# A change to a kernel

A Trainium2 kernel in Tile for eight cores. Each change is traced through the code before it is run; then its result is given, and at the end why.

## The inputs

From the reference program:

~~~python
D_MODEL = 1024
BATCH = 1
SEQ = 2048
DEPTH = 1
MIX_WIDTH = D_MODEL
FOURIER_WIDTH = MIX_WIDTH // 2
FOURIER_GROUPS = 8
FOURIER_GROUP_DIM = FOURIER_WIDTH // FOURIER_GROUPS
HYENA_WIDTH = MIX_WIDTH - FOURIER_WIDTH
HYENA_ORDER = 2
SHORT_CONV = 3
POS_BANDS = 16
POS_EMB_DIM = 1 + 2 * POS_BANDS
FILTER_HIDDEN = 64
FILTER_INNER_LAYERS = 2
N_DIRECTIONS = 2
IN_WIDTH = FOURIER_WIDTH + (HYENA_ORDER + 1) * HYENA_WIDTH
D_FF = 4 * D_MODEL
DECAY_TARGET = 1e-2
FAST_DECAY_PCT = 0.3
SLOW_DECAY_PCT = 1.5
MAX_DECAY = math.log(DECAY_TARGET) / FAST_DECAY_PCT
MIN_DECAY = math.log(DECAY_TARGET) / SLOW_DECAY_PCT
EPS = 1e-5
kernel_name = 'hybrid_fnet_hyena_parallel_block'
_drawn_inputs = setup_float32
def setup_float32(seed: int = 0) -> dict:
    key = jax.random.key(0)
    ks = jax.random.split(key, 20)
    f32 = jnp.float32
    def nrm(k, shape, scale):
        return jax.random.normal(k, shape, f32) * scale
    def gain(k, shape):
        return 1.0 + 0.02 * jax.random.normal(k, shape, f32)
    return {
        'x': jax.random.normal(ks[0], (BATCH, SEQ, D_MODEL), f32),
        'g_mix': gain(ks[1], (DEPTH, D_MODEL)),
        'w_in': nrm(ks[2], (DEPTH, D_MODEL, IN_WIDTH), D_MODEL ** -0.5),
        'conv_w': nrm(ks[3], (DEPTH, SHORT_CONV, (HYENA_ORDER + 1) * HYENA_WIDTH), SHORT_CONV ** -0.5),
        'conv_b': nrm(ks[4], (DEPTH, (HYENA_ORDER + 1) * HYENA_WIDTH), 0.01),
        'filt_w0': nrm(ks[5], (DEPTH, POS_EMB_DIM, FILTER_HIDDEN), POS_EMB_DIM ** -0.5),
        'filt_b0': nrm(ks[6], (DEPTH, FILTER_HIDDEN), 0.1),
        'filt_w_inner': nrm(ks[7], (DEPTH, FILTER_INNER_LAYERS, FILTER_HIDDEN, FILTER_HIDDEN), FILTER_HIDDEN ** -0.5),
        'filt_b_inner': nrm(ks[8], (DEPTH, FILTER_INNER_LAYERS, FILTER_HIDDEN), 0.1),
        'filt_freq': gain(ks[9], (DEPTH, FILTER_HIDDEN)),
        'filt_w_out': nrm(ks[10], (DEPTH, FILTER_HIDDEN, HYENA_ORDER * N_DIRECTIONS * HYENA_WIDTH), FILTER_HIDDEN ** -0.5),
        'long_d': nrm(ks[11], (DEPTH, HYENA_ORDER, HYENA_WIDTH), 0.1),
        'g_fourier': gain(ks[12], (DEPTH, FOURIER_WIDTH)),
        'g_hyena': gain(ks[13], (DEPTH, HYENA_WIDTH)),
        'w_out': nrm(ks[14], (DEPTH, MIX_WIDTH, D_MODEL), MIX_WIDTH ** -0.5),
        'g_mlp': gain(ks[15], (DEPTH, D_MODEL)),
        'w_fc1': nrm(ks[16], (DEPTH, D_MODEL, D_FF), D_MODEL ** -0.5),
        'w_fc2': nrm(ks[17], (DEPTH, D_FF, D_MODEL), D_FF ** -0.5),
        'g_final': gain(ks[18], (D_MODEL,)),
    }
def setup_float32(seed=0):
    import zlib
    import numpy as np
    out = dict(_drawn_inputs(seed))
    spreads = {}
    factors = {'g_fourier': 5.386, 'g_hyena': 5.459, 'g_mlp': 3.789, 'g_final': 2.909}
    for name, (base, spread) in spreads.items():
        noise = np.random.default_rng([zlib.crc32(name.encode()), seed]).standard_normal(out[name].shape)
        drawn = base * np.exp(spread * noise) if base else spread * noise
        out[name] = __import__('jax').numpy.asarray(drawn.astype(out[name].dtype))
    for name, factor in factors.items():
        out[name] = (out[name] * factor).astype(out[name].dtype)
    return out
def setup_inputs():
    return {k: jnp.asarray(v).astype(jnp.bfloat16) for k, v in setup_float32(0).items()}
~~~

## The kernel

This version passes the check below.

~~~python
import math
import numpy as np
import concourse.bass as bass
from concourse import mybir
BF = mybir.dt.bfloat16
F16 = mybir.dt.float16
F32 = mybir.dt.float32
ACTF = mybir.ActivationFunctionType
ALU = mybir.AluOpType
GROUPS = [list(range(8))]
CORES = ("core_a", "core_b", "hbm")
MAGIC = 12582912.0
EPS = 1e-5
WARM = 9
def input_shard_spec():
    return {
        "x": (None, CORES, None),
        "long_d": (None, None, CORES),
    }
def _block8(m):
    out = np.zeros((16, 8, 16, 8), np.float64)
    for c in range(8):
        out[:, c, :, c] = m
    return out.reshape(128, 128)
def _tables():
    n1 = np.arange(128)
    n2 = np.arange(16)
    k1 = np.arange(128)
    kk = k1 + 0.5
    ri = lambda z: np.concatenate([z.real, z.imag], axis=1)
    E = np.exp(-2j * np.pi * np.outer(n1, kk) / 256)
    Er = -np.exp(-2j * np.pi * np.outer(255 - n1, kk) / 256)
    tw = np.repeat(np.exp(-2j * np.pi * np.outer(n2, kk) / 4096), 8, axis=0)
    f16 = np.exp(-2j * np.pi * np.outer(n2, n2) / 16)
    C, S = _block8(f16.real), _block8(-f16.imag)
    G = 2.0**-5
    E2 = np.exp(-2j * np.pi * np.outer(n1, k1) / 128)
    tw2 = np.repeat(np.exp(-2j * np.pi * np.outer(n2, k1) / 2048), 8, axis=0)
    def two(a, b, za=None, zb=None):
        a, b = a.copy(), b.copy().reshape(128, 16, 8)[:, :, ::-1].reshape(128, 128)
        rows = np.arange(128) % 8 == 0
        if za:
            a[rows] = 0
        if zb:
            b[rows] = 0
        return np.concatenate([a, b], axis=1)
    gen = [two(C, C), two(S, S), two(C, -C), two(-S, S)]
    spec = [two(C, C, zb=1), two(S, S, zb=1)]
    a, b = two(C, C, za=1), two(C, -C)
    rows = (np.arange(128) % 8 == 0)[:, None]
    cspr, cspi = two(-S, S).copy(), two(C, -C).copy()
    lo = np.arange(256)[None, :] < 128
    cspr = np.where(rows, np.where(lo, 0.0, two(C, C)), cspr)
    cspi = np.where(rows, np.where(lo, 0.0, two(S, S)), cspi)
    spec += [cspi, cspr]
    cols = [ri(E), ri(Er), tw.real, tw.imag, C, S, -S,
            np.concatenate([C, S], 1) * G, np.concatenate([-S, C], 1) * G,
            ri(E2), tw2.real, tw2.imag, *gen, *spec]
    names = ["E", "Er", "twr", "twi", "C", "S", "mS", "Ya", "Yb", "E2", "t2r", "t2i",
             "g0", "g1", "g2", "g3", "s0", "s1", "s2", "s3"]
    offs, o = {}, 0
    for n, c in zip(names, cols):
        offs[n] = (o, c.shape[1])
        o += c.shape[1]
    cA = np.concatenate(cols, axis=1).astype(np.float16)
    en = []
    for s in range(16):
        z = np.exp(2j * np.pi * np.outer(kk, 16 * n1 + s) / 4096) * 2.0**-6
        en += [z.real, -z.imag]
    eN = np.concatenate(en, axis=1).astype(np.float16)
    m = np.arange(64)
    D = np.zeros((64, 64))
    for s in range(64):
        D[:, s] = np.cos(2 * np.pi * m * s / 64) if s <= 32 else np.sin(2 * np.pi * m * (s - 32) / 64)
    D /= math.sqrt(2048 * 64)
    l = 2048
    pos = np.arange(l, dtype=np.float32)
    t = pos / np.float32(l - 1)
    bands = np.linspace(1e-4, 15, 16, dtype=np.float32)
    ang = (np.float32(2.0 * np.pi) * pos / np.float32(l))[:, None] * bands[None, :]
    z = np.concatenate([t[:, None], np.cos(ang), -np.sin(ang)], axis=-1)
    zt = np.zeros((128, 8, 128), np.float32)
    zz = z.reshape(128, 16, 33)
    for h in range(2):
        zt[64 * h:64 * h + 33] = zz[:, 8 * h:8 * h + 8, :].transpose(2, 1, 0)
    zt = zt.reshape(128, 1024).astype(np.float16)
    dmin, dmax = math.log(1e-2) / 1.5, math.log(1e-2) / 0.3
    delta = np.abs(np.linspace(dmin, dmax, 512)).reshape(8, 64)
    jf = 16 * n1[:, None] + n2[None, :]
    jb = np.where(n2[None, :] == 0, 16 * (n1[:, None] + 1), 16 * n1[:, None] + 16 - n2[None, :])
    dec = np.stack([np.exp(-(j / 2047.0)[None, :, :, None] * delta[:, None, None, :]) for j in (jf, jb)], axis=2)
    dec = dec.reshape(8, 128, 2, 16, 8, 8).transpose(0, 1, 2, 4, 3, 5).reshape(8, 128, 2 * 1024).astype(np.float16)
    oc = np.arange(128)
    sel = (oc[:, None] % 8 == oc[None, :] % 8).astype(np.float32)
    f32s = sel
    return cA, offs, eN, D.astype(np.float32), zt, dec, f32s
def _ap(base, off, dims):
    return bass.AP(base.tensor, base.offset + off, [list(base.ap[0])] + [list(d) for d in dims])
def kernel(tc, ins, outs):
    import ml_dtypes
    nc = tc.nc
    V, A, G, T, SY = nc.vector, nc.scalar, nc.gpsimd, nc.tensor, nc.sync
    out = outs[0]
    cA_np, offs, eN_np, D_np, zt_np, dec_np, sel_np = _tables()
    idn_np = np.zeros((128, 320), np.float32)
    idn_np[:, :128] = np.eye(128)
    idn_np[:64, 128:192] = D_np
    idn_np[:, 192:320] = sel_np
    idn_np = idn_np.astype(ml_dtypes.bfloat16)
    NA = cA_np.shape[1]
    NA1 = offs["Ya"][0]
    d_cA = nc.inline_tensor(cA_np, name="c_a")
    d_eN = nc.inline_tensor(eN_np, name="c_en")
    d_id = nc.inline_tensor(idn_np, name="c_id")
    d_zt = nc.inline_tensor(zt_np, name="c_zt")
    d_dec = nc.inline_tensor(dec_np, name="c_dec")
    with tc.sbuf_pool(name="pers", bufs=1) as PP, tc.psum_pool(name="ps", bufs=4) as PS:
        def bank(name, tag, dt=F32, n=512):
            return PS.tile([128, n], dt, name=name, tag={"c":"a"}.get(tag, tag), bufs={"a": 3, "b": 5, "c": 3}[tag])
        x = PP.tile([128, 2, 1024], BF, name="x")
        yT = PP.tile([128, 8, 2, 128], BF, name="yT")
        xT = PP.tile([128, 8, 2, 128], BF, name="xT", tag="hT")
        ident = PP.tile([128, 320], BF, name="ident")
        gv = PP.tile([128, 3, 8], BF, name="gv")
        gvf = PP.tile([128, 3, 8], F32, name="gvf")
        st = PP.tile([128, 40], F32, name="st")
        wout = PP.tile([128, 8, 1024], BF, name="wout", tag="w16")
        x1 = PP.tile([128, 2, 1024], F32, name="x1")
        big = lambda n: PP.tile([128, 8192], BF, name=n, tag="w1", bufs=4)
        mhalf = PP.tile([128, 16], F32, name="mhalf")
        gate = PP.tile([1, 64], BF, name="gate")
        G.memset(mhalf[:], -0.5)
        epst = PP.tile([128, 1], F32, name="epst")
        G.memset(epst[:], EPS)
        A.activation(st[:, 39:40], mhalf[:, 0:1], ACTF.Sin)
        def rstd(dst, src, n):
            G.tensor_scalar(out=dst, in0=src, scalar1=1.0 / n, scalar2=EPS, op0=ALU.mult, op1=ALU.add)
            G.tensor_tensor(out=dst, in0=dst, in1=mhalf[:, 0:dst.shape[-1]], op=ALU.pow)
        def rstd_act(dst, src, n):
            A.activation(dst, src, ACTF.Sqrt, scale=1.0 / n, bias=epst[:, 0:1])
            V.reciprocal(out=dst, in_=dst)
        FPC = tc.sbuf_pool(name="front", bufs=1)
        FP = FPC.__enter__()
        cA = FP.tile([128, NA], F16, name="cA")
        eN = FP.tile([128, 32, 128], F16, name="eN")
        ct = lambda n: cA[:, offs[n][0]:offs[n][0] + offs[n][1]]
        winA, winB = big("winA"), big("winB")
        e1 = big("e1")
        Hk = [e1[:, 0:2048], e1[:, 2048:4096]]
        dec = e1[:, 4096:6144].bitcast(F16)
        zt = e1[:, 6144:7168].bitcast(F16)
        e2 = big("e2")
        srcs = [e2[:, 0:2048], e2[:, 2048:4096]]
        fu = e2[:, 4096:6144].bitcast(F32)
        fr = e2[:, 6144:8192].bitcast(F32)
        W0 = FP.tile([128, 3, 128], BF, name="W0")
        fb = FP.tile([128, 4], BF, name="fb")
        fbf = FP.tile([128, 8], F32, name="fbf")
        wos = FP.tile([64, 4, 64], BF, name="wos")
        wo = FP.tile([128, 2, 2, 2, 64], BF, name="wo")
        ldv = FP.tile([8, 16], BF, name="ldv")
        ldf = FP.tile([128, 16], F32, name="ldf")
        cwr = FP.tile([128, 256], BF, name="cwr")
        cwf = FP.tile([128, 8], F32, name="cwf")
        brow = FP.tile([128, 256], BF, name="brow")
        ones = FP.tile([128, 128], BF, name="ones")
        f32s = FP.tile([128, 128], F32, name="f32s")
        RT = FP.tile([128, 2, 3, 128], BF, name="RT")
        H = FP.tile([128, 8, 130], F16, name="H")
        H0 = FP.tile([128, 128], F16, name="H0")
        Pt = [FP.tile([128, 2052], BF, name=f"Pt{i}") for i in range(2)]
        wi = ins["w_in"][0]
        xs = FP.tile([128, 2, 1024], BF, name="xs", tag="sq", bufs=2)
        dg = FP.tile([128, 2, 128], F16, name="dg")
        G.memset(W0[:], 0.0)
        SY.dma_start(out=x[:], in_=ins["x"][0].rearrange("(p two) d -> p two d", two=2))
        SY.dma_start(out=W0[0:33, 0, 0:64], in_=ins["filt_w0"][0])
        SY.dma_start(out=zt, in_=d_zt[:, :])
        SY.dma_start(out=W0[0:64, 1:3, 0:64], in_=ins["filt_w_inner"][0].rearrange("j a b -> a j b"))
        SY.dma_start(out=fb[0:64, 0:1], in_=ins["filt_b0"][0].unsqueeze(1))
        SY.dma_start(out=fb[0:64, 1:3], in_=ins["filt_b_inner"][0].rearrange("j a -> a j"))
        SY.dma_start(out=fb[0:64, 3:4], in_=ins["filt_freq"][0].unsqueeze(1))
        SY.dma_start(out=ident[:], in_=d_id[:, :])
        SY.dma_start(out=gv[:, 0], in_=ins["g_mix"][0].rearrange("(k p) -> p k", p=128))
        def load_win(win, col):
            for t, c in col:
                for q in range(4):
                    SY.dma_start(out=win[:].rearrange("p (k t c) -> p k t c", k=8, t=2)[:, 2 * q:2 * q + 2, t],
                                 in_=wi[q * 256:(q + 1) * 256, c:c + 512].rearrange("(k p) c -> p k c", p=128))
        load_win(winA, ((1, 1536), (0, 512)))
        SY.dma_start(out=cA[:, 0:NA1], in_=d_cA[:, 0:NA1])
        load_win(winB, ((0, 0), (1, 1024)))
        SY.dma_start(out=cA[:, NA1:NA], in_=d_cA[:, NA1:NA])
        SY.dma_start(out=gv[:, 1], in_=ins["g_mlp"][0].rearrange("(k p) -> p k", p=128))
        SY.dma_start(out=gv[:, 2, 0:4], in_=ins["g_fourier"][0].rearrange("(k p) -> p k", p=128))
        SY.dma_start(out=gv[:, 2, 4:8], in_=ins["g_hyena"][0].rearrange("(k p) -> p k", p=128))
        pid = G.partition_id()
        G.memset(wo[:], 0.0)
        G.memset(brow[:], 0.0)
        G.memset(cwr[:], 0.0)
        own = bass.ds(pid * 64, 64)
        G.dma_start(out=wos[:], in_=ins["filt_w_out"][0].rearrange("a (e c) -> a e c", c=512)[:, :, own])
        cws = ins["conv_w"][0].rearrange("j (t c) -> j t c", t=3)
        cbs = ins["conv_b"].rearrange("o (t c) -> o t c", t=3)
        def rest_pool():
            G.dma_start(out=dec, in_=d_dec[bass.ds(pid, 1)].rearrange("o p f -> (o p) f"))
            G.dma_start(out=cwr[0:3, 0:128].rearrange("j (t c) -> j t c", t=2), in_=cws[:, 0::2, own])
            G.dma_start(out=cwr[0:3, 192:256], in_=cws[:, 1, own])
            G.dma_start(out=brow[0:1, 0:128].rearrange("j (t c) -> j t c", t=2), in_=cbs[:, 0::2, own])
            G.dma_start(out=brow[0:1, 192:256], in_=cbs[:, 1, own])
            G.dma_start(out=ldv[:], in_=ins["long_d"][0].rearrange("o (g c) -> c (o g)", c=8))
            G.memset(ones[:], 1.0)
            G.memset(ldf[:], 0.0)
            G.memset(RT[:, 1], 0.0)
            G.memset(H[:, :, 128:130], 0.0)
            G.memset(H0[:], 0.0)
            for i in range(2):
                G.memset(Pt[i][:, 0:2], 0.0)
                G.memset(Pt[i][:, 2050:2052], 0.0)
        def exchange(dst, src, pat):
            with tc.collective(replica_groups=GROUPS, shared_outs=[dst], sems=1) as cc:
                (recv,) = cc.sems
                inc = cc.remote_dma_broadcast_einops(dst, src, remote_sem=recv, rearrange=pat)
                cc.wait_inc(recv, inc, acquire=[dst])
        def send(i):
            dstP = Pt[i][:, 2:2050].rearrange("p (r f) -> p r f", r=8)
            exchange(dstP, srcs[i].rearrange("p (s f) -> p s f", s=8), "R p S f -> S p R f")
        def mm_in(i, t, j, k, out_):
            c0 = k * 1024 + t * 512 + j * 128
            T.matmul(out_, lhsT=(winA, winB)[i][:, c0:c0 + 128], rhs=xT[:, k].rearrange("p b q -> p (b q)"), start=(k == 0), stop=(k == 7))
        def evac_in(i, t, j, pi, n):
            sv = srcs[i].rearrange("p (s q b) -> p s q b", s=8, b=2)
            for u in range(2):
                s0 = 2 * j + u
                dst = sv[64 * t:64 * t + 64, s0:s0 + 2 * n - 1:2].rearrange("p s q b -> p s b q")
                ps_ = pi[64 * u:64 * u + 64, 0:256 * n].rearrange("p (s b q) -> p s b q", s=n, b=2)
                if u:
                    A.activation(dst, ps_, ACTF.Copy)
                else:
                    V.tensor_copy(dst, ps_)
        def load_after(src, loads):
            first = SY.dma_start(out=gate[0:1, 0:src.shape[-1]], in_=src)
            with tc.issue_after(first.ins):
                loads()
        w1 = []
        def load_w1(q0, q1):
            for q in range(q0, q1):
                w1.append(big(f"w1_{q}"))
                for h in range(2):
                    SY.dma_start(out=w1[q][:, h * 4096:(h + 1) * 4096].rearrange("p (k f) -> p k f", k=4),
                                 in_=ins["w_fc1"][0, h * 512:(h + 1) * 512, q * 1024:(q + 1) * 1024].rearrange("(k p) f -> p k f", p=128))
        H2 = [FP.tile([128, 1024], F16, name=f"H2{j}", tag="h2", bufs=2) for j in range(2)]
        pmt = {}
        def f_mm(j, hh):
            cur = zt if j == 0 else H2[j - 1]
            pmt[hh] = bank("pm", "a")
            T.matmul(pmt[hh][:], lhsT=W0[:, j], rhs=cur[:, hh * 512:(hh + 1) * 512], start=True, stop=True)
        def f_u(j, hh):
            A.activation(fu[:, hh * 512:(hh + 1) * 512], pmt[hh][:], ACTF.Identity, scale=fbf[:, 4:5], bias=fbf[:, 5 + j:6 + j])
        def f_red(hh):
            u = fu[:, hh * 512:(hh + 1) * 512]
            r1 = fr[:, hh * 512:(hh + 1) * 512]
            V.tensor_scalar(out=r1, in0=u, scalar1=MAGIC, scalar2=None, op0=ALU.add)
            V.scalar_tensor_tensor(out=r1, in0=r1, scalar=MAGIC, in1=u, op0=ALU.subtract, op1=ALU.subtract)
        def f_sin(j, hh):
            r1 = fr[:, hh * 512:(hh + 1) * 512]
            if j < 2:
                A.activation(H2[j][:, hh * 512:(hh + 1) * 512], r1, ACTF.Sin, scale=-6.283185)
            else:
                A.activation(H[:, hh * 4:hh * 4 + 4, 0:128], r1.rearrange("p (a b) -> p a b", a=4), ACTF.Sin, scale=-6.283185)
        xtp = {}
        def x_mm(k2):
            pt = xtp[k2] = bank("xtp", "a")
            for k in range(2):
                for b in range(2):
                    c0 = (k2 * 2 + k) * 128
                    T.matmul(pt[:, (k * 2 + b) * 128:(k * 2 + b + 1) * 128], lhsT=x[:, b, c0:c0 + 128], rhs=dg[:, b], start=True, stop=True)
        def x_ev(kk):
            src = xtp[kk // 2][:, (kk % 2) * 256:(kk % 2) * 256 + 256]
            dst = xT[:, kk].rearrange("p b q -> p (b q)")
            if kk % 2:
                A.activation(dst, src, ACTF.Copy, scale=gvf[:, 0, kk:kk + 1])
            else:
                V.tensor_scalar(out=dst, in0=src, scalar1=gvf[:, 0, kk:kk + 1], scalar2=None, op0=ALU.mult)
        wov = [[wo[:, h, d].rearrange("p o c -> p (o c)") for d in range(2)] for h in range(2)]
        pht = {}
        def h_mm(d, qt):
            ph = pht[d, qt] = bank("ph", "b")
            for q in range(4):
                n2 = qt * 4 + q
                o_ = ph[:, q * 128:(q + 1) * 128]
                if d == 0:
                    T.matmul(o_, lhsT=H[:, n2 % 8, 0:128], rhs=wov[n2 // 8][0], start=True, stop=(n2 > 0))
                    if n2 == 0:
                        T.matmul(o_, lhsT=H0[:], rhs=wov[0][1], start=False, stop=True)
                elif n2 == 0:
                    T.matmul(o_, lhsT=H[:, 0, 1:129], rhs=wov[0][1], start=True, stop=True)
                else:
                    m2 = 16 - n2
                    T.matmul(o_, lhsT=H[:, m2 % 8, 0:128], rhs=wov[m2 // 8][1], start=True, stop=True)
        def h_ev(d, qt):
            ph = pht[d, qt]
            if d:
                hx = FP.tile([128, 512], BF, name="hx", tag="hx", bufs=2)
                A.activation(hx[:], ph[:], ACTF.Copy)
                ph = hx
            for o in range(2):
                V.tensor_tensor(out=_ap(Hk[d], o * 1024 + qt * 32, [[128, 8], [8, 4], [1, 8]]),
                                in0=_ap(ph[:], o * 64, [[8, 8], [128, 4], [1, 8]]),
                                in1=_ap(dec, d * 1024 + qt * 32, [[128, 8], [8, 4], [1, 8]]), op=ALU.mult)
        E_ = mybir.EngineType
        with tc.manual_schedule(engines={E_.PE, E_.DVE, E_.Activation, E_.Pool}):
            wz = FP.tile([128, 512], BF, name="wz", tag="hx", bufs=2)
            V.memset(wz[:], 0.0)
            pwz = bank("pwz", "b")
            for _ in range(WARM):
                T.matmul(pwz[:], lhsT=wz[:, 0:128], rhs=wz[:], start=True, stop=True)
            A.activation(xs[:, 0], x[:, 0], ACTF.Square, accum_out=st[:, 0:1])
            V.scalar_tensor_tensor(out=xs[:, 1], in0=x[:, 1], scalar=1.0, in1=x[:, 1], op0=ALU.mult, op1=ALU.mult, accum_out=st[:, 1:2])
            rstd(st[:, 2:4], st[:, 0:2], 1024)
            rest_pool()
            V.tensor_copy(W0[64:128, 0, 64:128], W0[0:64, 0, 0:64])
            V.tensor_copy(W0[64:128, 1:3, 64:128], W0[0:64, 1:3, 0:64])
            V.tensor_copy(fbf[0:64, 0:4], fb[0:64])
            V.tensor_copy(fbf[64:128, 0:4], fb[0:64])
            V.tensor_scalar(out=fbf[:, 4:5], in0=fbf[:, 3:4], scalar1=1.0 / (2 * math.pi), scalar2=None, op0=ALU.mult)
            for j in range(3):
                V.tensor_mul(fbf[:, 5 + j:6 + j], fbf[:, j:j + 1], fbf[:, 4:5])
            f_mm(0, 0)
            f_mm(0, 1)
            f_u(0, 0)
            f_u(0, 1)
            for b in range(2):
                V.tensor_scalar(out=dg[:, b], in0=ident[:, 0:128], scalar1=st[:, 2 + b:3 + b], scalar2=None, op0=ALU.mult)
            V.tensor_copy(gvf[:, 0], gv[:, 0])
            x_mm(0)
            f_red(0)
            f_sin(0, 0)
            x_mm(1)
            x_ev(0)
            x_ev(1)
            f_red(1)
            f_sin(0, 1)
            x_mm(2)
            x_ev(2)
            x_ev(3)
            x_mm(3)
            x_ev(4)
            x_ev(5)
            f_mm(1, 0)
            x_ev(6)
            x_ev(7)
            f_mm(1, 1)
            f_u(1, 0)
            f_u(1, 1)
            f_red(0)
            f_sin(1, 0)
            f_red(1)
            f_sin(1, 1)
            pv = [bank("pv", "b") for _ in range(4)]
            for k in range(8):
                for j in range(4):
                    mm_in(0, 1, j, k, pv[j][:, 0:256])
                if k == 3:
                    f_mm(2, 0)
                    f_mm(2, 1)
                    f_u(2, 0)
                    f_u(2, 1)
                    f_red(0)
                    f_sin(2, 0)
                    f_red(1)
                    f_sin(2, 1)
            for h in range(2):
                V.tensor_copy(wo[64 * h:64 * h + 64, h].rearrange("p d o c -> p o d c"), wos[:].rearrange("p (o d) c -> p o d c", o=2))
            V.tensor_copy(H0[:, 0:1], H[:, 0, 0:1])
            V.tensor_copy(f32s[:], ident[:, 192:320])
            for j in range(4):
                evac_in(0, 1, j, pv[j], 1)
            for q in range(4):
                if q % 2 == 0:
                    pi = bank("pi", "a")
                for k in range(8):
                    mm_in(0, 0, q, k, pi[:, (q % 2) * 256:(q % 2) * 256 + 256])
                h_mm(0, q)
                h_ev(0, q)
                if q % 2:
                    evac_in(0, 0, q - 1, pi, 2)
            send(0)
            for q in range(4):
                h_mm(1, q)
                h_ev(1, q)
            pcw = bank("pcw", "c")
            for i in range(2):
                T.matmul(pcw[:, i * 4:i * 4 + 4], lhsT=cwr[:, i * 128:(i + 1) * 128], rhs=ident[:, 0:4], start=True, stop=True)
            V.tensor_copy(cwf[:], pcw[:, 0:8])
            V.tensor_copy(RT[0:64, 1, 1, 0:64], ident[0:64, 128:192])
            for j in range(3):
                V.tensor_scalar(out=RT[:, 0, j], in0=ident[:, 0:128], scalar1=cwf[:, j:j + 1], scalar2=None, op0=ALU.mult)
                V.tensor_scalar(out=RT[64:128, 1, j, 64:128], in0=ident[64:128, 64:128], scalar1=cwf[64:128, 4 + j:5 + j], scalar2=None, op0=ALU.mult)
            V.tensor_copy(ldf[0:8, :], ldv[:])
        def load_mid():
            SY.dma_start(out=eN[:].rearrange("p a b -> p (a b)"), in_=d_eN[:, :])
        load_after(Pt[0][0:1, 2:66], load_mid)
        def load_mid2():
            for k in range(2):
                SY.dma_start(out=wout[:, k * 4:k * 4 + 4], in_=ins["w_out"][0, k * 512:(k + 1) * 512].rearrange("(k p) d -> p k d", p=128))
            load_w1(0, 2)
        def inproj1():
            for t in range(2):
                for j in range(4):
                    if j % 2 == 0:
                        pi = bank("pi", "a")
                    for k in range(8):
                        mm_in(1, t, j, k, pi[:, (j % 2) * 256:(j % 2) * 256 + 256])
                    if j % 2:
                        evac_in(1, t, j - 1, pi, 2)
                        yield
            send(1)
            load_after(Pt[1][0:1, 2:66], load_mid2)
            yield
        s16 = FP.tile([128, 2, 16], F32, name="s16")
        ssb = FP.tile([128, 16], F32, name="ssb")
        done = set()
        def sumsq():
            pss = bank("pss", "c")
            sqs = []
            for d in range(2):
                sq = FP.tile([128, 2048], BF, name=f"sq{d}", tag="sq", bufs=2)
                for h in range(2):
                    A.activation(sq[:, h * 1024:(h + 1) * 1024], Hk[d][:, h * 1024:(h + 1) * 1024], ACTF.Square)
                sqs.append(sq)
            yield
            for i in range(16):
                for d in range(2):
                    T.matmul(pss[:, i:i + 1], lhsT=sqs[d][:, i * 128:(i + 1) * 128], rhs=ones[:, 0:1], start=(d == 0), stop=(d == 1))
            V.tensor_copy(ssb[:], pss[:, 0:16])
            psd = bank("psd", "c")
            T.matmul(psd[:, 0:16], lhsT=f32s[:], rhs=ssb[:], start=True, stop=True)
            T.matmul(psd[:, 16:32], lhsT=f32s[:], rhs=ldf[:], start=True, stop=True)
            V.tensor_copy(s16[:, 1], psd[:, 16:32])
            A.activation(s16[:, 0], psd[:, 0:16], ACTF.Sqrt, bias=epst[:, 0:1])
            V.reciprocal(out=s16[:, 0], in_=s16[:, 0])
            done.add("s16")
            yield
        flat = lambda t: t[:].rearrange("p a b c -> p (a b c)")
        def sb(name, tag, bufs=5):
            return FP.tile([128, 2, 2, 128], BF, name=name, tag=tag, bufs=bufs)
        def twiddle(pu, tr, ti, W):
            ub = sb("ub", "t0")
            A.activation(flat(ub), pu[:], ACTF.Copy)
            yield
            ta, tb = sb("ta", "a0"), sb("tb", "b0")
            g4 = lambda t: t[:].rearrange("p a b c -> p (a b) c")
            V.tensor_tensor(out=g4(ta), in0=g4(ub), in1=_ap(tr, 0, [[0, 4], [1, 128]]), op=ALU.mult)
            V.tensor_tensor(out=g4(tb), in0=g4(ub), in1=_ap(ti, 0, [[0, 4], [1, 128]]), op=ALU.mult)
            P = sb("P", "p0")
            W.tensor_tensor(out=P[:, :, 0], in0=ta[:, :, 0], in1=tb[:, :, 1], op=ALU.subtract)
            W.tensor_tensor(out=P[:, :, 1], in0=ta[:, :, 1], in1=tb[:, :, 0], op=ALU.add)
            yield P
        def w2(P):
            px = bank("px", "b")
            T.matmul(px[:, 0:256], lhsT=ct("C"), rhs=P[:, :, 0], start=True, stop=False)
            T.matmul(px[:, 0:256], lhsT=ct("S"), rhs=P[:, :, 1], start=False, stop=True)
            T.matmul(px[:, 256:512], lhsT=ct("C"), rhs=P[:, :, 1], start=True, stop=False)
            T.matmul(px[:, 256:512], lhsT=ct("mS"), rhs=P[:, :, 0], start=False, stop=True)
            return px
        Kr = FP.tile([128, 2, 8, 128], BF, name="Kr")
        Ki = FP.tile([128, 2, 8, 128], BF, name="Ki")
        def spec(o, s):
            while o and ("Z", 0) not in done:
                yield
            pu = bank("pu", "b")
            for g in range(2):
                cg = s * 2 + g
                for d, e in ((0, "E"), (1, "Er")):
                    T.matmul(pu[:, g * 256:(g + 1) * 256], lhsT=Hk[d][:, (o * 8 + cg) * 128:(o * 8 + cg + 1) * 128],
                             rhs=ct(e), start=(d == 0), stop=(d == 1))
            yield
            for P in twiddle(pu, ct("twr"), ct("twi"), V if o == 0 else G):
                yield
            px = w2(P)
            while "s16" not in done:
                yield
            for g in range(2):
                cg = s * 2 + g
                i = o * 8 + cg
                A.activation(Kr[:, o, cg], px[:, g * 128:(g + 1) * 128], ACTF.Identity,
                             scale=s16[:, 0, i:i + 1], bias=s16[:, 1, i:i + 1])
                A.activation(Ki[:, o, cg], px[:, 256 + g * 128:256 + (g + 1) * 128], ACTF.Copy, scale=s16[:, 0, i:i + 1])
            done.add(("K", o, s))
            yield
        Z = [FP.tile([128, 2, 8, 16, 8], BF, name=f"Z{i}") for i in range(2)]
        def tstage(i):
            for qt in range(4):
                pz = bank("pz", "c")
                for q in range(4):
                    n2 = qt * 4 + q
                    o_ = pz[:, q * 128:(q + 1) * 128]
                    taps = [_ap(Pt[i][:], 2 + n2 + j - 1, [[16, 128]]) for j in range(3)]
                    c0 = 64 * i
                    if i:
                        T.matmul(o_[:, 0:64], lhsT=taps[1], rhs=RT[:, 1, 1, 0:64], start=True, stop=True)
                    T.matmul(o_[:, c0:128], lhsT=ones[:], rhs=brow[:, i * 128 + c0:(i + 1) * 128], start=True, stop=False)
                    for j in range(3):
                        T.matmul(o_[:, c0:128], lhsT=taps[j], rhs=RT[:, i, j, c0:128], start=False, stop=(j == 2))
                dst = _ap(Z[i][:], qt * 32, [[128, 16], [8, 4], [1, 8]])
                src = _ap(pz[:], 0, [[8, 16], [128, 4], [1, 8]])
                if i and qt % 2:
                    A.activation(dst, src, ACTF.Copy)
                else:
                    V.tensor_copy(dst, src)
                if qt == 3:
                    done.add(("Z", i))
                yield
        Yf = FP.tile([128, 16, 64], BF, name="Yf")
        R2 = [PP.tile([128, 8, 128], BF, name=f"R{i}") for i in range(2)]
        Pf = FP.tile([128, 8, 2, 128], BF, name="Pf", tag="sq", bufs=2)
        def fourier():
            while ("Z", 1) not in done:
                yield
            for s in range(4):
                pu = bank("puf", "b")
                for g in range(2):
                    T.matmul(pu[:, g * 256:(g + 1) * 256], lhsT=Z[1][:, 0, s * 2 + g].rearrange("p n c -> p (n c)"),
                             rhs=ct("E2"), start=True, stop=True)
                yield
                ub = sb("ubf", "t0")
                A.activation(flat(ub), pu[:], ACTF.Copy)
                yield
                ta, tb = sb("taf", "a0"), sb("tbf", "b0")
                g4 = lambda t: t[:].rearrange("p a b c -> p (a b) c")
                V.tensor_tensor(out=g4(ta), in0=g4(ub), in1=_ap(ct("t2r"), 0, [[0, 4], [1, 128]]), op=ALU.mult)
                V.tensor_tensor(out=g4(tb), in0=g4(ub), in1=_ap(ct("t2i"), 0, [[0, 4], [1, 128]]), op=ALU.mult)
                G.tensor_tensor(out=Pf[:, 2 * s:2 * s + 2, 0], in0=ta[:, :, 0], in1=tb[:, :, 1], op=ALU.subtract)
                G.tensor_tensor(out=Pf[:, 2 * s:2 * s + 2, 1], in0=ta[:, :, 1], in1=tb[:, :, 0], op=ALU.add)
                yield
            for g in range(4):
                pf = bank("pf", "c")
                pre = "s" if g == 0 else "g"
                seq = [(0, 0, 0), (0, 1, 1), (1, 1, 2), (1, 0, 3)]
                for n, (c, r, w) in enumerate(seq):
                    T.matmul(pf[:, 0:256], lhsT=Pf[:, c * 4 + g, r], rhs=ct(pre + str(w)), start=(n == 0), stop=(n == 3))
                yield
                v3 = pf[:, 0:256].rearrange("p (h k m) -> p h k m", h=2, k=16)
                V.tensor_copy(Yf[:, :, 8 * g:8 * g + 8], v3[:, 0])
                if g:
                    A.activation(Yf[:, :, 57 - 8 * g:65 - 8 * g], v3[:, 1], ACTF.Copy)
                else:
                    A.activation(Yf[:, :, 57:64], v3[:, 1, :, 0:7], ACTF.Copy)
                    A.activation(Yf[:, :, 32:33], v3[:, 1, :, 7:8], ACTF.Copy)
            done.add("yf")
            yield
        Yh = FP.tile([128, 16, 64], BF, name="Yh")
        z1 = FP.tile([128, 8, 16, 8], BF, name="z1")
        Qs = {}
        def conv(o, s):
            zs = Z[0][:, 1] if o == 0 else z1[:]
            ch = s // 2
            while ("Z", 0) not in done or (o and ("z1", ch) not in done):
                yield
            pu = bank("puz", "b")
            for g in range(2):
                T.matmul(pu[:, g * 256:(g + 1) * 256], lhsT=zs[:, s * 2 + g].rearrange("p n c -> p (n c)"),
                         rhs=ct("E"), start=True, stop=True)
            yield
            for P in twiddle(pu, ct("twr"), ct("twi"), V):
                yield
            px = w2(P)
            yield
            xb = sb("xb", "t0")
            A.activation(flat(xb), px[:], ACTF.Copy)
            yield
            while ("K", o, s) not in done:
                yield
            tc_, td = sb("tc", "a0"), sb("td", "b0")
            for t_, K in ((tc_, Kr), (td, Ki)):
                V.tensor_tensor(out=t_[:].rearrange("p r a b -> p r (a b)"), in0=xb[:].rearrange("p r a b -> p r (a b)"),
                                in1=_ap(K[:, o, s * 2:s * 2 + 2], 0, [[0, 2], [1, 256]]), op=ALU.mult)
            Y = sb("Y", "p0")
            V.tensor_tensor(out=Y[:, 0], in0=tc_[:, 0], in1=td[:, 1], op=ALU.subtract)
            V.tensor_tensor(out=Y[:, 1], in0=tc_[:, 1], in1=td[:, 0], op=ALU.add)
            yield
            pq = bank("pq", "b")
            for g in range(2):
                T.matmul(pq[:, g * 256:(g + 1) * 256], lhsT=Y[:, 0, g], rhs=ct("Ya"), start=True, stop=False)
                T.matmul(pq[:, g * 256:(g + 1) * 256], lhsT=Y[:, 1, g], rhs=ct("Yb"), start=False, stop=True)
            yield
            if s % 2 == 0:
                Qs[o, ch] = FP.tile([128, 32, 32], BF, name="Q", tag="q0", bufs=2)
            Q = Qs[o, ch]
            A.activation(Q[:].rearrange("p n (g c) -> p g n c", g=4)[:, s % 2 * 2:s % 2 * 2 + 2],
                         pq[:].rearrange("p (g n c) -> p g n c", g=2, n=32), ACTF.Copy)
            yield
            if s % 2 == 0:
                return
            pw = bank("pw", "b")
            for n2 in range(16):
                for r in range(2):
                    T.matmul(pw[:, n2 * 32:(n2 + 1) * 32], lhsT=eN[:, n2 * 2 + r], rhs=Q[:, r * 16 + n2], start=(r == 0), stop=(r == 1))
            yield
            pwv = pw[:].rearrange("p (n g c) -> p g n c", n=16, g=4)
            while o and ("Z", 1) not in done:
                yield
            gt = Z[0][:, 0] if o == 0 else Z[1][:, 1]
            dst = z1[:, ch * 4:ch * 4 + 4] if o == 0 else Yh[:, :, ch * 32:ch * 32 + 32].rearrange("p n (g c) -> p g n c", g=4)
            V.tensor_tensor(out=dst, in0=pwv, in1=gt[:, ch * 4:ch * 4 + 4], op=ALU.mult)
            done.add(("z1", ch) if o == 0 else ("yh", ch))
            yield
        def run(lanes):
            lanes = [(list(j), w, []) for j, w in lanes]
            while any(j or a for j, _, a in lanes):
                for jobs, width, act in lanes:
                    while jobs and len(act) < width:
                        act.append(jobs.pop(0))
                    for g in list(act):
                        if next(g, "end") == "end":
                            act.remove(g)
        tc.keep_in_program_order(V.tensor_copy(gvf[:, 1:3], gv[:, 1:3]))
        def branch(i):
            c = 4 + 2 * i
            sc = FP.tile([128, 2, 8, 64], BF, name="sc", tag="sc", bufs=2)
            rv = R2[i][:].rearrange("p r (l c) -> p l r c", l=2)
            sj = FP.tile([128, 2, 8, 64], BF, name="sj", tag="sj", bufs=1)
            if i:
                V.tensor_copy(sc[:], rv)
            for l in range(2):
                A.activation(sj[:, l], rv[:, l], ACTF.Square, accum_out=st[:, c + l:c + l + 1])
            rstd_act(st[:, c:c + 2], st[:, c:c + 2], 512)
            if i == 0:
                for l in range(2):
                    V.tensor_scalar(out=sc[:, l], in0=rv[:, l], scalar1=st[:, c + l:c + l + 1], scalar2=None, op0=ALU.mult)
            pt = bank("ytp", "c", BF, 1024)
            for kt in range(4):
                for l in range(2):
                    T.transpose(pt[:, (kt * 2 + l) * 128:(kt * 2 + l + 1) * 128],
                                sc[:, l, 2 * kt:2 * kt + 2].rearrange("p r c -> p (r c)"), ident[:, 0:128])
            yield
            for kt in range(4):
                src = pt[:, kt * 256:(kt + 1) * 256]
                dst = yT[:, i * 4 + kt]
                if i == 0:
                    dst = dst.rearrange("p b (k q) -> p k q b", k=2)
                    src = src.rearrange("p (k q b) -> p k q b", k=2, b=2)
                else:
                    dst = dst.rearrange("p b q -> p (b q)")
                g = gvf[:, 2, i * 4 + kt:i * 4 + kt + 1]
                if kt % 2:
                    A.activation(dst, src, ACTF.Copy, scale=g)
                else:
                    V.tensor_scalar(out=dst, in0=src, scalar1=g, scalar2=None, op0=ALU.mult)
            yield
            if i == 0:
                for b in range(2):
                    for h in range(2):
                        po = bank("pof", "c")
                        for k in range(4):
                            T.matmul(po[:], lhsT=yT[:, k, b], rhs=wout[:, k, h * 512:(h + 1) * 512], start=(k == 0), stop=(k == 3))
                        V.tensor_tensor(out=x1[:, b, h * 512:(h + 1) * 512], in0=po[:], in1=x[:, b, h * 512:(h + 1) * 512], op=ALU.add)
                        yield
        def fourier_out():
            while "yf" not in done:
                yield
            exchange(R2[0][:], Yf[:].rearrange("p (s k) c -> p s (k c)", s=8), "R p S f -> S p R f")
            load_after(R2[0][0:1, 0, 0:64], lambda: load_w1(2, 4))
            yield
            yield from branch(0)
        run([([spec(0, s) for s in range(4)] + [conv(o, s) for o in range(2) for s in range(4)], 4),
             ([tstage(0), inproj1(), tstage(1)], 1),
             ([sumsq()] + [spec(1, s) for s in range(4)], 1),
             ([fourier(), fourier_out()], 1)])
        exchange(R2[1][:], Yh[:].rearrange("p (b l) c -> p b (l c)", b=8), "R (S a) b f -> S (a b) R f")
        for _ in branch(1):
            pass
        FPC.__exit__(None, None, None)
        with tc.sbuf_pool(name="back", bufs=1, reuse_waits="tile") as BP:
            gfin = BP.tile([128, 1024], BF, name="gfin")
            w2t = [BP.tile([128, 8, 1024], BF, name=f"w2_{q}") for q in range(4)]
            def load_w2():
                for q in range(4):
                    for h in range(2):
                        SY.dma_start(out=w2t[q][:, h * 4:h * 4 + 4],
                                     in_=ins["w_fc2"][0, q * 1024 + h * 512:q * 1024 + (h + 1) * 512, :].rearrange("(k p) d -> p k d", p=128))
                SY.dma_start(out=gfin[:], in_=ins["g_final"][:].unsqueeze(0).to_broadcast([128, 1024]))
            load_after(R2[1][0:1, 0, 0:64], load_w2)
            hT = PP.tile([128, 8, 2, 128], BF, name="hmT", tag="hT")
            x1b = BP.tile([128, 2, 1024], BF, name="x1b")
            pos = []
            for b in range(2):
                pt = bank("htp", "b", BF, 1024)
                for h in range(2):
                    hs = slice(h * 512, (h + 1) * 512)
                    po = bank("po", "ab"[h])
                    for k in range(4, 8):
                        T.matmul(po[:], lhsT=yT[:, k, b], rhs=wout[:, k, hs], start=(k == 4), stop=(k == 7))
                    V.scalar_tensor_tensor(out=x1b[:, b, hs], in0=po[:], scalar=st[:, 6 + b:7 + b],
                                           in1=x1[:, b, hs], op0=ALU.mult, op1=ALU.add)
                    pos.append((po, b, hs))
                    for k in range(h * 4, h * 4 + 4):
                        T.transpose(pt[:, k * 128:(k + 1) * 128], x1b[:, b, k * 128:(k + 1) * 128], ident[:, 0:128])
                    for k in range(h * 4, h * 4 + 4):
                        src = pt[:, k * 128:(k + 1) * 128]
                        if k % 2:
                            A.activation(hT[:, k, b], src, ACTF.Copy, scale=gvf[:, 1, k:k + 1])
                        else:
                            V.tensor_scalar(out=hT[:, k, b], in0=src, scalar1=gvf[:, 1, k:k + 1], scalar2=None, op0=ALU.mult)
            for po, b, hs in pos:
                V.scalar_tensor_tensor(out=x1[:, b, hs], in0=po[:], scalar=st[:, 6 + b:7 + b],
                                       in1=x1[:, b, hs], op0=ALU.mult, op1=ALU.add)
            for b in range(2):
                sj = BP.tile([128, 1024], BF, name="sjb", tag="sjb", bufs=1)
                A.activation(sj[:], x1[:, b], ACTF.Square, accum_out=st[:, 8 + b:9 + b])
            V.tensor_scalar(out=st[:, 8:10], in0=st[:, 8:10], scalar1=1.0 / 1024, scalar2=EPS, op0=ALU.mult, op1=ALU.add)
            V.reciprocal(out=st[:, 8:10], in_=st[:, 8:10])
            aT = PP.tile([128, 32, 256], BF, name="aT", tag="w16")
            for f2 in range(16):
                pm = bank("pm1", "ab"[f2 % 2])
                for f in range(2):
                    fb_ = f2 * 2 + f
                    for k in range(8):
                        c0 = k * 1024 + (fb_ % 8) * 128
                        T.matmul(pm[:, f * 256:(f + 1) * 256], lhsT=w1[fb_ // 8][:, c0:c0 + 128],
                                 rhs=hT[:, k].rearrange("p b q -> p (b q)"), start=(k == 0), stop=(k == 7))
                rl = BP.tile([128, 512], BF, name="rl", bufs=3)
                A.activation(rl[:], pm[:], ACTF.Relu)
                V.scalar_tensor_tensor(out=aT[:, f2 * 2:f2 * 2 + 2].rearrange("p a b -> p (a b)"), in0=pm[:], scalar=0.0, in1=rl[:], op0=ALU.max, op1=ALU.mult)
            for b in range(2):
                ob = BP.tile([128, 1024], BF, name="ob", bufs=2)
                sj = BP.tile([128, 1024], BF, name="sjb", tag="sjb", bufs=1)
                for h in range(2):
                    hs = slice(h * 512, (h + 1) * 512)
                    pm = bank("pm2", "ab"[h])
                    for f in range(32):
                        T.matmul(pm[:], lhsT=aT[:, f, b * 128:(b + 1) * 128],
                                 rhs=w2t[f // 8][:, f % 8, hs], start=(f == 0), stop=(f == 31))
                    V.scalar_tensor_tensor(out=x1[:, b, hs], in0=pm[:], scalar=st[:, 8 + b:9 + b], in1=x1[:, b, hs], op0=ALU.mult, op1=ALU.add)
                    A.activation(sj[:, hs], x1[:, b, hs], ACTF.Square, accum_out=st[:, 12 + 2 * b + h:13 + 2 * b + h])
                V.tensor_tensor(out=st[:, 16 + b:17 + b], in0=st[:, 12 + 2 * b:13 + 2 * b], in1=st[:, 13 + 2 * b:14 + 2 * b], op=ALU.add)
                rstd_act(st[:, 16 + b:17 + b], st[:, 16 + b:17 + b], 1024)
                V.scalar_tensor_tensor(out=ob[:], in0=x1[:, b], scalar=st[:, 16 + b:17 + b], in1=gfin[:], op0=ALU.mult, op1=ALU.mult)
                ga = big(f"ga{b}")
                gav = ga[:].rearrange("p (r f) -> p r f", r=8)
                with tc.collective(replica_groups=GROUPS, shared_outs=[gav], sems=1) as cc:
                    (recv,) = cc.sems
                    inc = cc.remote_dma_broadcast_einops(gav, ob[:], remote_sem=recv, repeat="R p f -> S p R f")
                    cc.wait_inc(recv, inc, acquire=[gav])
                SY.dma_start(out=out[0].rearrange("(r p two) d -> p two r d", r=8, two=2)[:, b], in_=gav)
~~~

## The check

Each version is built for the chip and then run in the instruction-level simulator with its race detector on. The run must end, and the outputs must be finite and agree with the reference within bounds. A version can fail by a data race, a semaphore race, a deadlock, NaN or inf, wrong values, a read of memory that it has not written, or a refusal by the build. The simulator fills memory that was never written with NaN and refuses most reads of bytes that still belong to an earlier tile. Tile gives a tile its slot at its first write; tiles of one tag take their slots in the order in which the code first writes them, while other ready work may be reordered; a deadlock over slots is found when the kernel is built. The race detector takes semaphore waits and drains, with what follows from them, as order. Queue order serves between TensorE's matmuls and transposes, except in the row-tile case below; on another engine it does not order a compute instruction's write after an earlier compute instruction's read, whatever the distance. It also counts as data races, when nothing orders them, two engines on one PSUM bank and 32-partition quadrant, reads included; two matmuls from different row tiles of one tiling mode into one bank and quadrant; and two Pool instructions in which different Q7 cores both read or both write the same 16 partitions, the cores being counted from each operand's start partition. A wait on an engine's compute instruction covers its earlier compute instructions. Most reads of SBUF or PSUM bytes last written under another tensor's name are refused, padding included.

## Change 1, to the kernel above

~~~diff
--- before.py
+++ after.py
@@ -610,14 +610,18 @@
             lanes = [(list(j), w, []) for j, w in lanes]
             while any(j or a for j, _, a in lanes):
                 for jobs, width, act in lanes:
-                    while jobs and len(act) < width:
+                    if jobs and len(act) < width:
                         act.append(jobs.pop(0))
                     for g in list(act):
                         if next(g, "end") == "end":
                             act.remove(g)
-        tc.keep_in_program_order(V.tensor_copy(gvf[:, 1:3], gv[:, 1:3]))
+        def step(g, n=1):
+            for _ in range(n):
+                next(g, None)
         def branch(i):
             c = 4 + 2 * i
+            if i == 0:
+                tc.keep_in_program_order(V.tensor_copy(gvf[:, 1:3], gv[:, 1:3]))
             sc = FP.tile([128, 2, 8, 64], BF, name="sc", tag="sc", bufs=2)
             rv = R2[i][:].rearrange("p r (l c) -> p l r c", l=2)
             sj = FP.tile([128, 2, 8, 64], BF, name="sj", tag="sj", bufs=1)
@@ -664,10 +668,22 @@
             load_after(R2[0][0:1, 0, 0:64], lambda: load_w1(2, 4))
             yield
             yield from branch(0)
-        run([([spec(0, s) for s in range(4)] + [conv(o, s) for o in range(2) for s in range(4)], 4),
-             ([tstage(0), inproj1(), tstage(1)], 1),
-             ([sumsq()] + [spec(1, s) for s in range(4)], 1),
-             ([fourier(), fourier_out()], 1)])
+        with tc.manual_schedule(engines={E_.PE}):
+            ip, sq_, t0 = inproj1(), sumsq(), tstage(0)
+            sp = [spec(0, s) for s in range(4)]
+            step(ip, 2)
+            step(sq_)
+            for g in sp:
+                step(g)
+            for _ in range(4):
+                step(t0)
+                for g in sp[:2]:
+                    step(g, 1) if _ < 2 else None
+            step(sq_)
+            run([(sp + [conv(o, s) for o in range(2) for s in range(4)], 4),
+                 ([ip, tstage(1)], 1),
+                 ([spec(1, s) for s in range(4)], 1),
+                 ([fourier(), fourier_out()], 1)])
         exchange(R2[1][:], Yh[:].rearrange("p (b l) c -> p b (l c)", b=8), "R (S a) b f -> S (a b) R f")
         for _ in branch(1):
             pass
~~~

### Trace

1. The hunks in order.
 - In `run`, `while jobs and len(act) < width` becomes `if`, so each lane admits at most one job per round.
 - A helper `step(g, n)` advances a generator.
 - The `gvf[:, 1:3]` copy moves from before `branch` into `branch(0)`.
 - The lane run is wrapped in `tc.manual_schedule(engines={E_.PE})`. Ahead of it come hand-driven steps of `inproj1`, `sumsq`, `spec(0, s)` and `tstage(0)`.
 - PSUM tags "a" (3 slots, also serving "c") and "b" (5 slots) are affected. So are SBUF tags t0, a0, b0, p0 (5 slots each), q0 (2), sq (2) and w1 (4). No shape or size changes.

2. Python mechanics. `step` has its own local `_`, so the outer `_` in `step(g, 1) if _ < 2 else None` is the 0..3 counter. Generators in `sp` are passed half advanced to `run`, where `next(g, "end")` continues them. `t0` stops after its fourth yield and `sq_` after its second. Is any work behind those yields lost? `tstage` adds `("Z", i)` before the yield at qt=3 and emits nothing after it. `sumsq` adds "s16" before its last yield. Nothing is lost.

3. The prefix in trace order. `step(ip, 2)` runs t=0, j=0..3 with two `pi` tiles, each evacuated before its yield. It reads `winB` and `xT`, both written before. `step(sq_)` writes `sq0` and `sq1` from `Hk`, whose `h_ev` writes precede it. The earlier tile of tag sq, `xs`, has its last access in the first block, so two slots suffice here.

4. Four `spec(0, s)` first steps write four `pu` tiles in tag "b", with no evacuation traced between. Does this, with PE now in fixed order, exhaust "b"? Four of five slots are held. The earlier `ph` tiles have readers on ACT and DVE that depend on no later matmul, and `pv` and `pwz` are older still. The next PE work is `tstage(0)`, which draws on tag "a". This closes.

5. The loop of four: trip 0 runs `tstage` qt=0 (a `pz` in tag "a", evacuated at once) and gives `sp[0]` and `sp[1]` their `ub` copies. Trip 1 runs qt=1 and their ta, tb and P. Trips 2 and 3 run only qt=2 and 3. Afterwards `sp[0]` and `sp[1]` hold a p0 slot each, and `pu` of `sp[2]` and `sp[3]` remain in "b". Two slots of "b" are held.

6. `tstage(0)` makes PE wait for `Pt[0]`. Can that wait depend on a later PE instruction? `send(0)` needs `srcs[0]`, filled by `evac_in(0, ...)` in the first manual block, so no. The edge columns of `Pt[0]` come from the `G.memset` calls in `rest_pool`. `RT[:, 0]`, `brow` and `ones` were also written earlier.

7. The second `step(sq_)` writes `pss`, copies to `ssb`, and writes `psd`. Although `pss` was created earlier, its slot is taken at its first matmul, so it did not occupy tag "a" during `tstage(0)`. The reads of `f32s`, `ldf` and `ones` follow their writes. `s16` is therefore produced before any `spec` uses it as scale.

8. Lane rounds by hand.
 - Round 1: `sp0` writes `px` and evacuates it to Kr/Ki; `ip` runs t=1, j=0..1; `spec(1,0)` passes its Z0 test and writes `pu`. Live in "b" at the end: pu2, pu3 and the new pu, three of five.
 - Round 2: `sp0` ends, `sp1` writes and evacuates `px`, `ip` runs j=2..3.
 - Round 3: `sp2` copies `ub`, `ip` does `send(1)` and `load_mid2`.
 - Round 4: `sp2` reaches P, `sp3` copies, `ip` ends, `spec(1,0)` evacuates its `px`.
 - Round 5: `conv(0,0)` writes `puz`, and `tstage(1)` starts, with PE waiting on `Pt[1]`.

9. Does the wait on `Pt[1]` close a cycle? `send(1)` needs only `srcs[1]`, whose matmuls came in rounds 1 and 2 and the prefix, all earlier on PE. The Pool work in `spec(1,0)` depends on matmuls already issued. The cores run the same program, so each peer's send also precedes this wait. No cycle.

10. Middle rounds. In round 8 `conv(0,0)` has `px`, `conv(0,1)` P, `conv(0,2)` ub and `conv(0,3)` pu. `spec(1,1)` has P, `tstage(1)` finishes and `fourier` writes `puf`. Tag "b" holds three tiles and p0 holds two. In round 11 "b" holds `pq`, `px`, the `pu` of `spec(1,2)` and `puf`: four of five. Lane 4 uses `Pf`, not p0, so p0 has at most 4+1 users.

11. The conv waits. `conv(0,s)` needs K(0,s), emitted in rounds 1, 2, 5 and 6, before any conv reaches its test. `conv(1,0)` is admitted near round 14 and idles until `("z1", 0)` in round 15. K(1,2) comes from a spec begun in round 11, and K(1,3) from one begun near round 16. Each `conv(1,s)` that waits holds one `xb` in t0. The spec it waits for needs one t0 slot, one slot each of a0, b0 and p0, and two passing "b" tiles. Fourier's `ubf` has readers that need no later matmul. No tag closes a cycle.

12. Tag q0: Q(0,0) is written in round 12 and last read by `pw` in round 14. Q(0,1) is first written in round 14. The Q tiles for o=1 come after the `pw` of `conv(0,1)` and of `conv(0,3)`, so a slot is always freed by an earlier PE instruction. With o=1, `pw` is read under Z1, done since round 8.

13. Tail of the run. `fourier` takes twelve yields to about round 19, then four `pf` tiles, each one slot of "a". `fourier_out` then exchanges R2[0] and loads w1_2 and w1_3 into the slots of `e1` and `e2`. The last `Hk` reader, `spec(1,3)`, is traced near round 16, so the slot of `e1` is freed by earlier PE work; `e2` is last read by `send(1)` in round 3. `Pf` takes a slot of tag sq, whose sq0/sq1 were last read in step 7. `branch(0)` uses `ytp` and `pof` in "a", each read by ACT or DVE with inputs ready. `wout` is loaded in round 3.

14. The moved copy: who reads `gvf[:, 1:3]` before it? The first readers are `branch(0)` (index 2), then `branch(1)` and the `hT` scaling (index 1). All are traced after the copy at the head of `branch(0)`. `gvf[:, 0]` is written separately and was read earlier. How `keep_in_program_order` works beside a PE-only manual block is not printed; the instruction is on DVE and needs only `gv`.

15. Banks and accumulation. Does the new interleaving open two groups in one bank? Each group is emitted whole between yields and closes before the next one opens in its tile, and live tiles do not share a bank. In `sumsq`, each column's group closes before the next opens. The Trainium skill's page "PSUM — Partial Sum Buffer" warns about two open groups in one bank and quadrant, and that case does not arise.

16. Weighing. Arithmetic and operands are unchanged, every read follows its write in trace order, and no counted tag exceeds its slots. The riskiest new access is the fixed PE order putting `tstage(1)`, which waits on `Pt[1]`, ahead of conv matmuls. It is closed by `send(1)`, which depends only on earlier matmuls. The four open `pu` tiles are closed by the five slots of "b". What remains is unseen builder behaviour. The forecast is a pass.

Verdict before the run: it passes the check (chance of passing: 86 in 100).

### Result

The version passed the check.

## Why change 1 passed

A near version read memory that it had not written, or went out of bounds:

~~~text
concourse.bass_interp.WorkerFailure: Worker process crashed during simulation: 1 (exit code 1), 2 (exit code 1), 3 (exit code 1), 4 (exit code 1), 5 (exit code 1), 6 (exit code 1), 7 (exit code 1), 8 (exit code 1)
Worker 1 raised RuntimeError: Attempt to read data for sbuf tensor gvf_105 (id: 11) accessed memory that's uninitialized
(The other workers' errors are in this exception's `raised`, and on stderr.)
~~~

From that version to this one:

~~~diff
--- before.py
+++ after.py
@@ -621,4 +621,6 @@
         def branch(i):
             c = 4 + 2 * i
+            if i == 0:
+                tc.keep_in_program_order(V.tensor_copy(gvf[:, 1:3], gv[:, 1:3]))
             sc = FP.tile([128, 2, 8, 64], BF, name="sc", tag="sc", bufs=2)
             rv = R2[i][:].rearrange("p r (l c) -> p l r c", l=2)
~~~

The place where this version could most easily have broken is the copy of the gain vectors. The change deletes `tc.keep_in_program_order(V.tensor_copy(gvf[:, 1:3], gv[:, 1:3]))` from its place before `branch`. Only `gvf[:, 0]` is written elsewhere, by `V.tensor_copy(gvf[:, 0], gv[:, 0])`.

Three later places read the other two rows: `g = gvf[:, 2, i * 4 + kt:i * 4 + kt + 1]` in both branches, and `gvf[:, 1, k:k + 1]` in the `hT` scaling. This version puts the copy back at the head of `branch` under `if i == 0:`. `branch(0)` runs inside `fourier_out()`, which `run` exhausts before `branch(1)` and the back part, so one copy precedes all three readers.

The near version differs only by those two added lines. Its message, "sbuf tensor gvf_105 ... accessed memory that's uninitialized", names the tensor whose rows 1 and 2 then have no writer. The message does not name the instruction; likely it is the first scaling in `branch(0)`. The deciding rule, that most reads of never-written memory are refused, this read of `gvf` among them, comes from the check and the message.

The fixed PE order also holds: `tstage(1)` waits for `Pt[1]`, and `send(1)` needs only `srcs[1]`, filled from matmuls issued earlier.

On a chip. No chip run of this version is shown, and a pass in the simulator leaves that open.

The trace in hindsight. The forecast was right. Step 14 decided it: it listed the readers of `gvf[:, 1:3]` and placed the copy ahead of them. Step 16 ranked the PE order as riskiest instead of this copy. For step 10, `conv(0,0)` starts in round 5, and `ub`, P and `px` follow in rounds 6, 7 and 8; `fourier` is first polled in round 1 and writes `puf` in round 8 because `tstage(1)` makes its fourth trip there. For step 11, `conv(0,0)` ends in round 13, so `conv(1,0)` is admitted in round 14.

To carry over. When a change deletes or moves the only write of part of a tile, list every later read of those rows and confirm that the write still stands ahead of the first one.
